# A change to a kernel

A Trainium2 kernel in Tile. Each change is traced through the code before it is run; then its result is given, and at the end why.

## The inputs

From the reference program:

~~~python
D_MODEL = 1024
BATCH = 1
SEQ = 128
DEPTH = 2
DEC_BATCH = 1
DEC_SEQ = 256
PAST_LEN = 128
GRID_W = 64
WIN_H = 8
WIN_W = 16
HEAD_DIM = 64
ATTN_WIDTH = D_MODEL // 2
N_HEADS = ATTN_WIDTH // HEAD_DIM
SGU_WIDTH = D_MODEL // 4
SGU_GROUPS = 4
SGU_GROUP_DIM = SGU_WIDTH // SGU_GROUPS
CHUNK = 128
FNET_WIDTH = D_MODEL // 4
FNET_GROUPS = 4
FNET_GROUP_DIM = FNET_WIDTH // FNET_GROUPS
N_BRANCH = 3
D_FF = 2816
N_MOD = 9
Q_BLOCK = 128
IN_SPLITS = [ATTN_WIDTH, 2 * ATTN_WIDTH, 3 * ATTN_WIDTH, 3 * ATTN_WIDTH + SGU_WIDTH,
             3 * ATTN_WIDTH + 2 * SGU_WIDTH, 3 * ATTN_WIDTH + 2 * SGU_WIDTH + FNET_WIDTH]
IN_COLS = IN_SPLITS[-1] + N_BRANCH * D_MODEL
MOD_SCALE = 0.3
RMS_EPS = 1e-6
NEG_INF = -1e30
kernel_name = 'hybrid_natten_sgu_fnet_macaron_step'
_drawn_inputs = setup_inputs
def setup_inputs(seed: int = 0) -> dict:
    key = jax.random.key(seed)
    ks = jax.random.split(key, 24)
    def nrm(k, shape, s):
        return jax.random.normal(k, shape, jnp.float32) * s
    return {
        'x_prompt': nrm(ks[0], (BATCH, SEQ, D_MODEL), 1.0),
        'x_sample': nrm(ks[1], (DEC_BATCH, DEC_SEQ, D_MODEL), 1.0),
        'cache_k': nrm(ks[2], (DEC_BATCH, DEPTH, PAST_LEN, N_HEADS, HEAD_DIM), 1.0),
        'cache_v': nrm(ks[3], (DEC_BATCH, DEPTH, PAST_LEN, N_HEADS, HEAD_DIM), 1.0),
        'c': nrm(ks[4], (DEC_BATCH, D_MODEL), 1.0),
        'c_ctx': nrm(ks[5], (D_MODEL,), 1.0),
        'w_mod': nrm(ks[6], (DEPTH, D_MODEL, N_MOD * D_MODEL), MOD_SCALE * D_MODEL ** -0.5),
        'b_mod': nrm(ks[7], (DEPTH, N_MOD * D_MODEL), 0.02),
        'g_norm': 1.0 + nrm(ks[8], (DEPTH, 3, D_MODEL), 0.02),
        'ffn_w_gate': nrm(ks[9], (DEPTH, 2, D_MODEL, D_FF), D_MODEL ** -0.5),
        'ffn_w_up': nrm(ks[10], (DEPTH, 2, D_MODEL, D_FF), D_MODEL ** -0.5),
        'ffn_w_down': nrm(ks[11], (DEPTH, 2, D_FF, D_MODEL), D_FF ** -0.5),
        'w_in': nrm(ks[12], (DEPTH, D_MODEL, IN_COLS), D_MODEL ** -0.5),
        'b_gate': nrm(ks[13], (DEPTH, N_BRANCH, D_MODEL), 0.02),
        'rpb': nrm(ks[14], (DEPTH, N_HEADS, 2 * WIN_H - 1, 2 * WIN_W - 1), 0.1),
        'sgu_norm': 1.0 + nrm(ks[15], (DEPTH, SGU_WIDTH), 0.02),
        'sgu_w': nrm(ks[16], (DEPTH, SGU_GROUPS, CHUNK, CHUNK), CHUNK ** -0.5),
        'sgu_b': nrm(ks[17], (DEPTH, SGU_GROUPS, CHUNK), 0.02),
        'p_attn': nrm(ks[18], (DEPTH, ATTN_WIDTH, D_MODEL), ATTN_WIDTH ** -0.5),
        'p_sgu': nrm(ks[19], (DEPTH, SGU_WIDTH, D_MODEL), SGU_WIDTH ** -0.5),
        'p_fnet': nrm(ks[20], (DEPTH, FNET_WIDTH, D_MODEL), FNET_WIDTH ** -0.5),
        'w_out': nrm(ks[21], (DEPTH, D_MODEL, D_MODEL), D_MODEL ** -0.5),
        'g_final': 1.0 + nrm(ks[22], (D_MODEL,), 0.02),
    }
def setup_inputs(seed=0):
    import zlib
    import numpy as np
    out = dict(_drawn_inputs(seed))
    spreads = {}
    factors = {'cache_k': 5.329,
     'cache_v': 4.448,
     'g_norm': 2.833,
     'b_gate': 8.0,
     'rpb': 64.0,
     'sgu_norm': 8.0,
     'sgu_b': 8.0,
     'g_final': 7.76}
    for name, (base, spread) in spreads.items():
        noise = np.random.default_rng([zlib.crc32(name.encode()), seed]).standard_normal(out[name].shape)
        drawn = base * np.exp(spread * noise) if base else spread * noise
        out[name] = __import__('jax').numpy.asarray(drawn.astype(out[name].dtype))
    for name, factor in factors.items():
        out[name] = (out[name] * factor).astype(out[name].dtype)
    return out
~~~

## The kernel

This version passes the check below. Parts that the changes do not touch are left out, as marked.

~~~python
from collections import deque
from contextlib import ExitStack
import numpy as np
import concourse.bass as bass
import concourse.tile as tile
from concourse import mybir
from concourse._compat import with_exitstack
F32 = mybir.dt.float32
F32R = mybir.dt.float32r
I32 = mybir.dt.int32
AF = mybir.ActivationFunctionType
ALU = mybir.AluOpType
AX = mybir.AxisListType
DM = 1024
NL = 2
DFF = 2816
NF = DFF // 128
NT = 384
# ... lines 19 to 35 left out
):
    nc = tc.nc
    PE, ACT, DVE, POOL, SP = nc.tensor, nc.scalar, nc.vector, nc.gpsimd, nc.sync
    const = ctx.enter_context(tc.tile_pool(name="const", bufs=1))
    hp = ctx.enter_context(tc.tile_pool(name="hp", bufs=1))
    zp = ctx.enter_context(tc.tile_pool(name="zp", bufs=1))
    rawp = ctx.enter_context(tc.tile_pool(name="rawp", bufs=2))
    hlp = ctx.enter_context(tc.tile_pool(name="hlp", bufs=NB))
    tmp = ctx.enter_context(tc.tile_pool(name="tmp", bufs=5))
    small = ctx.enter_context(tc.tile_pool(name="small", bufs=2))
    ps_mm = ctx.enter_context(tc.tile_pool(name="ps_mm", bufs=4, space=bass.MemoryType.PSUM))
    ps_a = ctx.enter_context(tc.tile_pool(name="ps_a", bufs=3, space=bass.MemoryType.PSUM))
    ps_m = ctx.enter_context(tc.tile_pool(name="ps_m", bufs=1, space=bass.MemoryType.PSUM))
# ... lines 49 to 52 left out
        return ps_a.tile([128, 512], F32, tag="a", name=name)
    def t384(name="t"):
        return tmp.tile([128, NT], F32, tag="t", name=name)
# ... lines 56 to 63 left out
    prow = [tmp.tile([128, 128], F32, tag="t", name=f"prow{l}") for l in range(NL)]
# ... lines 65 to 67 left out
    modt = [const.tile([128, 9, 8, 2], F32, name=f"modt{l}") for l in range(NL)]
# ... lines 69 to 85 left out
    def cond_setup():
        ps = abank("cT")
        pe_T(ps[:, 0:16], crow)
        th = small.tile([128, 16], F32, tag="cth", name="cth")
        ACT.activation(out=th, in_=ps[:, 0:16], func=AF.Tanh, scale=0.5)
        sl = small.tile([128, 16], F32, tag="csl", name="csl")
        DVE.scalar_tensor_tensor(out=sl, in0=th, scalar=1.0, in1=ps[:, 0:16], op0=ALU.add, op1=ALU.mult)
        for i in range(2):
            DVE.tensor_scalar(out=condT[:, :, i], in0=sl[:, 8 * i:8 * i + 8], scalar1=0.5, scalar2=None,
                              op0=ALU.mult)
    def pcol_setup(l):
        ps = abank("pT")
        pe_T(ps[:, 0:128], prow[l])
        DVE.tensor_copy(pcol[l], ps[:, 0:128])
        DVE.tensor_scalar(out=hbg[l], in0=pcol[l][:, 96:120], scalar1=0.5, scalar2=None, op0=ALU.mult)
    pending = []
    def flush():
# ... lines 103 to 112 stand in the diff
        for kk in range(2):
            for j in range(4):
                PE.matmul(acc[32 * j:32 * j + 32, 0:256], lhsT=condT[:, 2 * cc + kk, :],
                          rhs=raw[:, kk, j * 256:(j + 1) * 256],
                          start=(cc == 0 and kk == 0), stop=(cc == 3 and kk == 1))
        if cc == 3:
            flush()
            accs = small.tile([128, 256], F32, tag="accs", name="accs", bufs=1)
            ACT.copy(accs, acc[:, 0:256])
            def fin():
                ps = abank("msel")
                for t in range(2):
                    PE.matmul(ps[:, t * 8:t * 8 + 8], lhsT=accs[:, t * 128:(t + 1) * 128], rhs=sel,
                              start=True, stop=True)
                pv = ps[:, 0:16].rearrange("p (t j i) -> p t j i", t=2, j=4)
                mo = modt[l][:, seg].rearrange("p (j t) i -> p t j i", t=2)
                bo = pcol[l][:, seg * 8:seg * 8 + 8].rearrange("p (j t) -> p t j", t=2)
                for t in range(2):
                    DVE.tensor_tensor(out=mo[:, t], in0=pv[:, t],
                                      in1=bo[:, t].unsqueeze(2).to_broadcast([128, 4, 2]), op=ALU.add)
            pending.append(fin)
    modq = deque()
    mod_left = deque()
    def mod_half(pool, l, seg, hf):
        raws = {}
        accs = {}
        def load(cc):
            raws[cc] = pool.tile([128, 2, 512], F32, tag="mraw", name="mraw", bufs=2)
            c0 = seg * 1024 + hf * 512
            POOL.dma_start(out=raws[cc], in_=w_mod[l][cc * 256:(cc + 1) * 256, c0:c0 + 512]
                         .rearrange("(k p) m -> p k m", p=128))
        def mac(k, i):
            if k == 0 and i == 0:
                accs["d"] = pool.tile([128, 2, 512], F32, tag="macc", name="macc", bufs=1)
            acc = accs["d"]
            if k == 0:
                DVE.tensor_scalar(out=acc[:, i], in0=raws[0][:, 0], scalar1=condT[:, 0, i:i + 1], scalar2=None,
                                  op0=ALU.mult)
            else:
                DVE.scalar_tensor_tensor(out=acc[:, i], in0=raws[k // 2][:, k % 2], scalar=condT[:, k, i:i + 1],
                                         in1=acc[:, i], op0=ALU.mult, op1=ALU.add)
        def fin1():
            ps = ps_m.tile([128, 512], F32, tag="m", name="modacc")
            for i in range(2):
                for q in range(2):
                    j = 2 * i + q
                    PE.matmul(ps[32 * j:32 * j + 32, 0:256], lhsT=ones,
                              rhs=accs["d"][:, i, q * 256:(q + 1) * 256], start=True, stop=True)
            a = small.tile([128, 256], F32, tag="accs", name="accs", bufs=1)
            ACT.copy(a, ps[:, 0:256])
            accs["s"] = a
        def fin2():
# ... lines 165 to 168 left out
            mo = modt[l][:, seg, 4 * hf:4 * hf + 4, :].rearrange("p (q t) i -> p t i q", t=2)
            b0 = seg * 8 + 4 * hf
            bo = pcol[l][:, b0:b0 + 4].rearrange("p (q t) -> p t q", t=2)
            for t in range(2):
                DVE.tensor_tensor(out=mo[:, t], in0=ps[:, 4 * t:4 * t + 4].rearrange("p (i q) -> p i q", i=2),
                                  in1=bo[:, t].unsqueeze(1).to_broadcast([128, 2, 2]), op=ALU.add)
        ops = [lambda: (load(0), load(1))]
        for k in range(8):
            ops.append(lambda k=k: mac(k, 0))
            ops.append(lambda k=k: (mac(k, 1), load(k // 2 + 2) if k % 2 == 1 and k < 5 else None))
        return ops, fin1, fin2
    mod_done = set()
    mod_fin = []
    def mod_start(pool, half):
        ops, fin1, fin2 = mod_half(pool, *half)
# ... lines 184 to 199 stand in the diff
                    continue
                else:
                    return
            op = modq.popleft()
            if op is not None:
                op()
    def mod_need(pool, l, seg):
        while not ((l, seg, 0) in mod_done and (l, seg, 1) in mod_done):
            if modq:
                op = modq.popleft()
                if op is not None:
                    op()
            elif mod_fin:
                mod_fin.pop()()
            else:
                mod_start(pool, mod_left.popleft())
    def mod_close():
        while modq:
            modq_op = modq.popleft()
            if modq_op is not None:
                modq_op()
        while mod_fin:
            mod_fin.pop()()
    mod_raws = {}
    def mod_load(pool, l, seg, q):
        raw = pool.tile([128, 8, 256], F32, tag="st", name="rawm")
        c0 = seg * 1024 + q * 256
        SP.dma_start(out=raw, in_=w_mod[l][:, c0:c0 + 256].rearrange("(k p) m -> p k m", p=128))
        mod_raws[l, seg, q] = raw
    def mod_cols(l, seg, q):
        raw = mod_raws.pop((l, seg, q))
        acc = ps_m.tile([128, 512], F32, tag="m", name="modacc")
        for k in (0, 2, 4, 6, 1, 3, 5, 7):
            j = k // 2
            PE.matmul(acc[32 * j:32 * j + 32, 0:256], lhsT=condT[:, k, :], rhs=raw[:, k, :],
                      start=(k % 2 == 0), stop=(k % 2 == 1))
        accs = small.tile([128, 256], F32, tag="accs", name="accs", bufs=1)
        ACT.copy(accs, acc[:, 0:256])
        ps = abank("msel")
        for t in range(2):
            PE.matmul(ps[:, 2 * t:2 * t + 2], lhsT=accs[:, t * 128:(t + 1) * 128], rhs=sel2, start=True, stop=True)
        b0 = seg * 8 + 2 * q
        DVE.tensor_tensor(out=modt[l][:, seg, 2 * q:2 * q + 2, :],
                          in0=ps[:, 0:4].rearrange("p (t i) -> p t i", t=2),
                          in1=pcol[l][:, b0:b0 + 2].unsqueeze(2).to_broadcast([128, 2, 2]), op=ALU.add)
    hT = [hp.tile([128, NT], F32, name=f"h{m}") for m in range(ND)]
    st = {}
    def square_acc(m):
        if m == 0:
            a = tmp.tile([128, NT], F32, tag="ssqa", name="ssqa", bufs=1)
            ACT.activation(out=a, in_=hT[m], func=AF.Square)
            st["acc"] = a
        else:
            s = t384("sq")
            ACT.activation(out=s, in_=hT[m], func=AF.Square)
            DVE.tensor_tensor(out=st["acc"], in0=st["acc"], in1=s, op=ALU.add)
    def rstd_tok():
        ps = abank("ssq")
# ... lines 258 to 261 left out
        DVE.tensor_scalar(out=v, in0=ps[:, 0:3], scalar1=1.0 / DM, scalar2=EPS, op0=ALU.mult, op1=ALU.add)
# ... lines 263 to 265 left out
    def norm_scale(l, n, ks=slice(0, 8)):
        if ks.start == 0:
            st["s"] = small.tile([128, 8, 2], F32, tag="sg", name="sg")
        s = st["s"]
        g = pcol[l][:, 72 + 8 * n + ks.start:72 + 8 * n + ks.stop]
        DVE.scalar_tensor_tensor(out=s[:, ks], in0=modt[l][:, 3 * n + 1, ks], scalar=1.0,
                                 in1=g.unsqueeze(2).to_broadcast([128, ks.stop - ks.start, 2]),
                                 op0=ALU.add, op1=ALU.mult)
    def hs_tile(l, n, m):
        if m == 0:
            st["hs"] = ([], [])
        s, sh = st["s"], modt[l][:, 3 * n, m, :]
        hi = zp.tile([128, NX], F32R, tag=f"zh{m}", name=f"xh{m}")
        for (a, b, i) in RG:
            ACT.activation(out=hi[:, a:b], in_=hT[m][:, a:b], func=AF.Copy, scale=s[:, m, i:i + 1])
        ACT.copy(hi[:, NT:NX], sh)
        lo = zp.tile([128, NX], F32R, tag=f"zl{m}", name=f"xl{m}")
        for (a, b, i) in RG:
            DVE.scalar_tensor_tensor(out=lo[:, a:b], in0=hT[m][:, a:b], scalar=s[:, m, i:i + 1],
                                     in1=hi[:, a:b].bitcast(F32), op0=ALU.mult, op1=ALU.subtract)
        DVE.tensor_tensor(out=lo[:, NT:NX], in0=sh, in1=hi[:, NT:NX].bitcast(F32), op=ALU.subtract)
        st["hs"][0].append(hi)
        st["hs"][1].append(lo)
    def rstd_row(r):
# ... lines 290 to 293 left out
        st["rb"] = tmp.tile([128, NT], F32, tag="rbs", name="rbs", bufs=1)
        ACT.copy(st["rb"], rb[:, 0:NT])
    def norm_z(l, n, ks):
# ... lines 297 to 300 left out
        def mul(k):
            t = ts[k] = t384("zt")
            if k % 4 == 3:
                for (a, b, i) in RG:
                    DVE.scalar_tensor_tensor(out=t[:, a:b], in0=hT[k][:, a:b], scalar=s[:, k, i:i + 1],
                                             in1=rb[:, a:b], op0=ALU.mult, op1=ALU.mult)
            else:
                DVE.tensor_tensor(out=t, in0=hT[k], in1=rb, op=ALU.mult)
        mul(ks[0])
        for n_, k in enumerate(ks):
            t = ts[k]
            sh = modt[l][:, 3 * n, k, :]
# ... lines 313 to 316 left out
            else:
                u = t384("zu")
                for (a, b, i) in RG:
                    ACT.activation(out=u[:, a:b], in_=t[:, a:b], func=AF.Identity,
                                   scale=s[:, k, i:i + 1], bias=sh[:, i:i + 1])
                ACT.copy(hi[:, 0:NT], u)
# ... lines 323 to 325 left out
            if k % 4 == 3:
                for (a, b, i) in RG:
                    DVE.scalar_tensor_tensor(out=lo[:, a:b], in0=t[:, a:b], scalar=sh[:, i:i + 1],
                                             in1=hi[:, a:b].bitcast(F32), op0=ALU.add, op1=ALU.subtract)
            else:
                DVE.tensor_tensor(out=lo[:, 0:NT], in0=u, in1=hi[:, 0:NT].bitcast(F32), op=ALU.subtract)
            st["z"][0].append(hi[:, 0:NT])
            st["z"][1].append(lo[:, 0:NT])
    def resid(m, ps, gate, nxt):
# ... lines 335 to 343 stand in the diff
            for i, ps in zip(ids, pss):
                mm3(ps[:, 0:NX], wk(i, k), xk(st["hs"], k), k == 0, k == ND - 1)
            if k == 2:
                r = rstd_tok()
# ... lines 348 to 354 left out
    def raw_fin(ps, x):
        b = small.tile([128, 2], F32, tag="rawb", name="rawb")
        DVE.tensor_copy(b, ps[:, NT:NX])
        DVE.tensor_tensor(out=x, in0=ps[:, 0:NT], in1=st["rb"], op=ALU.mult)
        for (a, c_, i) in RG:
            DVE.tensor_scalar(out=x[:, a:c_], in0=x[:, a:c_], scalar1=b[:, i:i + 1], scalar2=None, op0=ALU.add)
    def split(dst_pool, u, tag, shape=None, bufs=None):
        shape = shape or [128, NT]
        hi = dst_pool.tile(shape, F32R, tag=tag + "h", name=tag + "h")
        ACT.copy(hi, u)
        lo = dst_pool.tile(shape, F32R, tag=tag + "l", name=tag + "l")
        DVE.tensor_tensor(out=lo, in0=u, in1=hi.bitcast(F32), op=ALU.subtract)
        return hi, lo
    class Chunk:
        def __init__(self, shape, loads):
            self.shape, self.loads, self.raw = shape, loads, None
        def get(self):
            if self.raw is None:
                flat = rawp.tile([128, 2048], F32, tag="raw", name="raw")
                k, n = self.shape
                self.raw = flat[:, 0:k * n].rearrange("p (k n) -> p k n", k=k)
                for (k0, k1, src) in self.loads:
                    SP.dma_start(out=self.raw[:, k0:k1, :], in_=src.rearrange("(k p) m -> p k m", p=128))
            return self.raw
# ... lines 379 to 384 stand in the diff
            it = items[nsplit[0]]
            raw = it["chunk"].get()
            k0, k1, n0, n1 = it["view"]
            v = raw[:, k0:k1, n0:n1]
# ... lines 389 to 393 left out
            ACT.copy(wh, v)
# ... lines 395 to 397 left out
    def add_item(chunk, view):
        items.append({"chunk": chunk, "view": view})
        return len(items) - 1
    def add_unit(fn, ids=()):
        units.append((list(ids), fn))
    def mm3(ps, w, x, first, last):
        (wh, wl), (xh, xl) = w, x
        PE.matmul(ps, lhsT=wh, rhs=xh, start=first, stop=False)
        PE.matmul(ps, lhsT=wh, rhs=xl, start=False, stop=False)
        PE.matmul(ps, lhsT=wl, rhs=xh, start=False, stop=last)
    def mm3t(ps, x, w, first, last):
        (wh, wl), (xh, xl) = w, x
        PE.matmul(ps, lhsT=xh, rhs=wh, start=first, stop=False)
        PE.matmul(ps, lhsT=xh, rhs=wl, start=False, stop=False)
        PE.matmul(ps, lhsT=xl, rhs=wh, start=False, stop=last)
# ... lines 413 to 415 left out
    def xk(x, k):
        return x[0][k], x[1][k]
    def ffn(l, f, n, nxt, first=False):
        S = {}
        def open_pool():
            S["es"] = ExitStack()
            S["pool"] = S["es"].enter_context(tc.tile_pool(name="ffn", bufs=1))
# ... lines 423 to 443 stand in the diff
                pss = [mmbank() for _ in ids]
                pl = st["startpool"]
                for q in range(4):
                    mod_load(pl, l, 3 * n + 1, q)
# ... lines 448 to 464 left out
        def first_joint(ids):
            def run():
                pss = raw_joint(ids, l, n)
                xs = []
                for ps in pss:
                    x = t384("gx")
                    raw_fin(ps, x)
                    xs.append(x)
# ... lines 473 to 476 left out
        def joint(ids, evs):
            def run():
                pss = [mmbank() for _ in ids]
# ... lines 480 to 486 left out
        def single(i, m, ev):
            def run():
# ... lines 489 to 493 left out
                pop()
            return run
        for mp in range(NF // 2):
# ... lines 497 to 501 left out
            if mp == 0 and first:
                add_unit(start_joint(ig + iu), ig + iu)
            elif mp == 0:
                holds.add(ig[0] + 4)
                add_unit(first_joint(ig), ig)
                S["ju"] = iu
            elif mp == 1 and not first:
# ... lines 509 to 517 left out
        def down(i, m, kb, nk):
            def run():
# ... lines 520 to 524 left out
                for k in range(nk):
                    mm3(ps[:, 0:NT], wk(i, k), (S["hh"][kb + k], S["hl"][kb + k]),
                        kb + k == 0, kb + k == NF - 1)
                flush()
                if kb + nk == NF:
                    resid(m, ps, S["gate"], nxt)
                if m < 6:
                    pop()
            return run
        def gate():
            mod_need(S["pool"], l, 3 * n + 2)
            if nxt is not None:
                mod_need(S["pool"], nxt[0], 3 * nxt[1])
# ... lines 538 to 544 stand in the diff
        for mp in range(4):
            for (kb, nk) in ((0, 8), (8, 8), (16, 6)):
                cd = Chunk((nk, 256), [(0, nk, ffn_w_down[l, f][kb * 128:(kb + nk) * 128,
                                                                mp * 256:mp * 256 + 256])])
                for e in range(2):
# ... lines 550 to 555 left out
    def mixer(l, nxt):
        S = {}
        fills = deque()
        att = deque()
        def P(shape, dt, tag):
            return S["pool"].tile(shape, dt, tag=tag, name=tag)
# ... lines 562 to 579 stand in the diff
            for e in range(2):
                off = rpb.offset + l * 8 * 465 + (5 - e) * 31 - 48
                POOL.dma_start(out=rb[64 * e:64 * e + 64],
                               in_=bass.AP(rpb.tensor, off, [[1, 64], [465, 8], [1, 219]]))
            S["rb"] = rb
            wsr = tmp.tile([128, 4, 128], F32, tag="ws", name="wsr", bufs=1)
            POOL.dma_start(out=wsr, in_=sgu_w[l].rearrange("g p q -> p g q"))
            S["wsr"] = wsr
            d = P([128, 1536], F32, "D")
# ... lines 589 to 594 left out
            S["sgn"] = P([128, 256], F32, "g10")
            bsb = S["bsb"] = P([128, 2, 128], F32, "g11")
# ... lines 597 to 600 left out
            vc = P([128, 512], F32, "vc")
            POOL.dma_start(out=vc, in_=cache_v[0, l].rearrange("t h d -> t (h d)"))
            S["vc"] = vc
        def ws_T():
# ... lines 605 to 607 left out
            S["wsT"] = P([128, 4, 128], F32, "pt")
            DVE.tensor_copy(S["wsT"], ps.rearrange("p (g q) -> p g q", g=4))
            kc = tmp.tile([128, 512], F32, tag="ws", name="kc", bufs=1)
            POOL.dma_start(out=kc, in_=cache_k[0, l].rearrange("t h d -> t (h d)"))
            S["kc"] = kc
        def tm(c0, ev):
            ids = []
            for kh in range(2):
                ck = Chunk((4, 512), [(0, 4, w_in[l][kh * 512:(kh + 1) * 512, c0:c0 + 512])])
                for half in range(2):
                    ids.append(add_item(ck, (2 * half, 2 * half + 2, 0, 512)))
            def mk(j, i):
                def run():
                    if j == 0:
                        S["tm"] = [mmbank() for _ in range(3)]
# ... lines 623 to 636 left out
        def fm(c0, ncols, ev, skip=0):
            for cc in range(skip, ncols // 256):
                ck = Chunk((8, 256), [(0, 8, w_in[l][:, c0 + cc * 256:c0 + cc * 256 + 256])])
                for e in range(2):
                    i = add_item(ck, (0, 8, e * 128, e * 128 + 128))
                    def run(i=i, m=2 * cc + e):
# ... lines 643 to 649 left out
        def gelu2(x, out, n):
            x2 = t384("gx2")[:, 0:n]
            ACT.activation(out=x2, in_=x, func=AF.Square)
            w = t384("gw")[:, 0:n]
            DVE.tensor_scalar(out=w, in0=x2, scalar1=0.044715, scalar2=1.0, op0=ALU.mult, op1=ALU.add)
            DVE.tensor_tensor(out=w, in0=w, in1=x, op=ALU.mult)
            th = t384("gth")[:, 0:n]
            ACT.activation(out=th, in_=w, func=AF.Tanh, scale=GC)
            DVE.scalar_tensor_tensor(out=out, in0=th, scalar=1.0, in1=x, op0=ALU.add, op1=ALU.mult)
        def ev_vf(pss):
            S["fv"] = P([128, 3, 512], F32, "A")
            vs, f = S["fv"][:, :, 0:256], S["fv"][:, :, 256:512]
            ss = small.tile([128, 3], F32, tag="vss", name="vss")
            for t in range(3):
                ACT.copy(f[:, t], pss[t][:, 256:512])
            xs = [pss[t][:, 0:256] for t in range(3)]
            ws = [t384("gx2")[:, 0:256] for t in range(3)]
            for w, x in zip(ws, xs):
                ACT.activation(out=w, in_=x, func=AF.Square)
            for w, x in zip(ws, xs):
                DVE.tensor_scalar(out=w, in0=w, scalar1=0.044715, scalar2=1.0, op0=ALU.mult, op1=ALU.add)
                DVE.tensor_tensor(out=w, in0=w, in1=x, op=ALU.mult)
            for w in ws:
                ACT.activation(out=w, in_=w, func=AF.Tanh, scale=GC)
            for t in range(3):
                DVE.scalar_tensor_tensor(out=vs[:, t], in0=ws[t], scalar=1.0, in1=xs[t], op0=ALU.add, op1=ALU.mult)
            for t in range(3):
                ACT.activation(out=ws[t], in_=vs[:, t], func=AF.Square, accum_out=ss[:, t:t + 1])
            va = small.tile([128, 3], F32, tag="vva", name="vva")
            DVE.tensor_scalar(out=va, in0=ss, scalar1=0.25 / 256, scalar2=EPS, op0=ALU.mult, op1=ALU.add)
            vr = small.tile([128, 3], F32, tag="vrs", name="vrs")
            POOL.tensor_tensor(out=vr, in0=va, in1=mhalf[:, 0:3], op=ALU.pow)
            DVE.tensor_scalar(out=vr, in0=vr, scalar1=0.5, scalar2=None, op0=ALU.mult)
            for t in range(3):
                DVE.scalar_tensor_tensor(out=vs[:, t], in0=vs[:, t], scalar=vr[:, t:t + 1], in1=S["sgn"],
                                         op0=ALU.mult, op1=ALU.mult)
            for m in range(2):
                att.append(lambda m=m: fnet1(m))
            for m in range(2):
                att.append(lambda m=m: fnet2(m))
        def fnet1(m):
# ... lines 691 to 697 left out
            for q in range(2):
                x = P([128, NT], F32, f"ob{m}{'hl'[q]}")
                ACT.copy(x[:, 0:128], pa[:, q * 128:(q + 1) * 128])
                DVE.tensor_copy(x[:, 128:384], pb[:, q * 256:(q + 1) * 256])
                S["fx", m, q] = x
        def fnet2(m):
# ... lines 704 to 706 left out
            S.setdefault("oc", []).append(split(S["pool"], ps[:, 0:NT], f"oc{m}"))
        def ev_us(m, ps):
            if m == 0:
                S["u"] = P([128, 2, NT], F32, "B")
# ... lines 711 to 716 stand in the diff
            for gt in range(2):
                ps = abank("sg")
                for t in range(3):
                    for e in range(2):
# ... lines 721 to 723 left out
                mx = t384("sgm")
                DVE.tensor_tensor(out=mx.rearrange("p (t q) -> p t q", t=3),
                                  in0=ps[:, 0:NT].rearrange("p (t q) -> p t q", t=3),
                                  in1=S["bsb"][:, gt].unsqueeze(1).to_broadcast([128, 3, 128]), op=ALU.add)
                DVE.scalar_tensor_tensor(out=mx, in0=S["u"][:, gt], scalar=0.5, in1=mx,
                                         op0=ALU.mult, op1=ALU.mult)
                S["ob"].append(split(S["pool"], mx, f"ob{gt}"))
        def bias_build():
            tb = P([128, 8, 6, 64], F32, "tb")
            POOL.memset(tb, NEG)
            for hh in range(0, 8, 2):
                ps = abank("rev")
                PE.matmul(ps[:, 0:438], lhsT=rev, rhs=S["rb"][:, hh:hh + 2, :], start=True, stop=True)
                pv = ps[:, 0:438].rearrange("p (h x) -> p h x", h=2)
                for s in range(6):
                    DVE.copy_predicated(tb[:, hh:hh + 2, s, :], win.unsqueeze(1).to_broadcast([128, 2, 64]),
                                        pv[:, :, 31 * s:31 * s + 64])
            S["tb"] = tb
        def kc_T():
# ... lines 743 to 745 left out
            S["kcT"] = P([128, 4, 128], F32, "kcT")
            ACT.copy(S["kcT"], ps.rearrange("p (j q) -> p j q", j=4))
        def ev_q(m, ps):
            ACT.copy(S["q"][m], ps[:, 0:NT])
        def ev_k(m, ps):
            if m == 0:
                S["k"] = [P([128, NT], F32, f"k{j}") for j in range(4)]
            ACT.copy(S["k"][m], ps[:, 0:NT])
            if m == 0:
                att.append(kc_T)
                att.append(bias_build)
            if m == 3:
                att.append(k_out)
        def k_out():
# ... lines 760 to 762 left out
            ko = tmp.tile([128, 512], F32, tag="ws", name="ko", bufs=1)
            DVE.tensor_copy(ko, ps)
            POOL.dma_start(out=new_k[0, l].rearrange("t h d -> t (h d)"), in_=ko)
        def ev_v(pss):
            S["v"] = P([128, 3, 512], F32, "v")
            for t in range(3):
                ACT.copy(S["v"][:, t], pss[t])
            POOL.dma_start(out=new_v[0, l].rearrange("t h d -> t (h d)"), in_=S["v"][:, 0])
            plan_attention()
        def rows(h):
            return slice(64 * (h % 2), 64 * (h % 2) + 64)
        def s_sample(h, qt):
            q0 = 128 + qt * 128
            ps = abank("S")
            PE.matmul(ps[:, 0:256], lhsT=S["q"][h // 2][rows(h), q0:q0 + 128],
                      rhs=S["k"][h // 2][rows(h), 128:384], start=True, stop=True)
            PE.matmul(ps[:, 256:384], lhsT=S["q"][h // 2][rows(h), q0:q0 + 128],
                      rhs=S["kcT"][rows(h), h // 2], start=True, stop=True)
            sc = t384("sc")
            tb = S["tb"][:, h].rearrange("p s k -> p (s k)")
            DVE.scalar_tensor_tensor(out=sc[:, 0:256], in0=ps[:, 0:256], scalar=0.125,
                                     in1=tb[:, (2 - 2 * qt) * 64:(2 - 2 * qt) * 64 + 256],
                                     op0=ALU.mult, op1=ALU.add)
            ACT.activation(out=sc[:, 256:384], in_=ps[:, 256:384], func=AF.Copy, scale=0.125)
            mx = small.tile([128, 1], F32, tag="mx", name="mx")
            DVE.reduce_max(out=mx, in_=sc, axis=AX.X)
            nm = small.tile([128, 1], F32, tag="nm", name="nm")
            DVE.tensor_scalar(out=nm, in0=mx, scalar1=-1.0, scalar2=None, op0=ALU.mult)
            sm = small.tile([128, 1], F32, tag="sm", name="sm")
            ACT.activation(out=sc, in_=sc, func=AF.Exp, bias=nm, accum_out=sm)
            rs = small.tile([128, 1], F32, tag="rs", name="rs")
            DVE.reciprocal(rs, sm)
            DVE.tensor_scalar(out=sc, in0=sc, scalar1=rs, scalar2=None, op0=ALU.mult)
            S["p", h, qt] = sc
        def t_sample(h, qt):
            sc = S.pop(("p", h, qt))
            ps = abank("pT")
            for j in range(3):
                pe_T(ps[:, j * 128:(j + 1) * 128], sc[:, j * 128:(j + 1) * 128])
            if qt == 0:
                S["pt", h] = S["pool"].tile([128, 3, 256], F32, tag=("B", "pt")[h % 2], name="pt")
            ACT.copy(S["pt", h][:, :, qt * 128:(qt + 1) * 128], ps[:, 0:384].rearrange("p (j q) -> p j q", j=3))
        def pv_sample(h):
            pt = S.pop(("pt", h))
# ... lines 807 to 810 left out
            for j in range(3):
                lhsT = S["v"][:, 1 + j, hs] if j < 2 else S["vc"][:, hs]
                PE.matmul(ps[rows(h), 0:256], lhsT=lhsT, rhs=pt[:, j], start=(j == 0), stop=(j == 2))
            if h % 2 == 1:
                j = h // 2
                ACT.copy(S["oa"][j][0][:, 128:384], ps[:, 0:256])
                DVE.tensor_tensor(out=S["oa"][j][1][:, 128:384], in0=ps[:, 0:256],
                                  in1=S["oa"][j][0][:, 128:384].bitcast(F32), op=ALU.subtract)
        def s_prompt(hg):
            ps = abank("Sp")
            for e in range(4):
                h = 2 * e + hg
                PE.matmul(ps[:, e * 128:(e + 1) * 128], lhsT=S["q"][h // 2][rows(h), 0:128],
                          rhs=S["k"][h // 2][rows(h), 0:128], start=True, stop=True)
            pv3 = ps.rearrange("p (e k) -> p e k", e=4)
            mx = small.tile([128, 4], F32, tag="mx4", name="mx4")
            DVE.reduce_max(out=mx, in_=pv3, axis=AX.X)
# ... lines 828 to 834 stand in the diff
            rs = small.tile([128, 4], F32, tag="rs4", name="rs4")
            DVE.reciprocal(rs, sm)
            DVE.tensor_tensor(out=pr, in0=pr, in1=rs.unsqueeze(2).to_broadcast([128, 4, 128]), op=ALU.mult)
            S["pp", hg] = pr
        def t_prompt(hg):
            pr = S.pop(("pp", hg))
# ... lines 841 to 850 stand in the diff
                PE.matmul(ps[rows(h), e * 128:(e + 1) * 128],
                          lhsT=S["v"][:, 0, h * 64:(h + 1) * 64], rhs=ppt[:, e], start=True, stop=True)
            pv3 = ps[rows(hg)].rearrange("p (e q) -> p e q", e=4)
            oh, ol = S["oahl"]
            ACT.copy(oh[rows(hg), :, 0:128], pv3)
            DVE.tensor_tensor(out=ol[rows(hg), :, 0:128], in0=pv3, in1=oh[rows(hg), :, 0:128].bitcast(F32),
                              op=ALU.subtract)
        def plan_attention():
            oah, oal = P([128, 4, NT], F32R, "R"), P([128, 4, NT], F32R, "A")
            S["oahl"] = (oah, oal)
            S["oa"] = [(oah[:, j], oal[:, j]) for j in range(4)]
            order = [(h, qt) for h in range(8) for qt in range(2)]
            stages = [lambda h=h, qt=qt: s_sample(h, qt) for h, qt in order]
            trans = [lambda h=h, qt=qt: t_sample(h, qt) for h, qt in order]
            for hg in range(2):
# ... lines 866 to 882 stand in the diff
                S["q"] = [P([128, NT], F32, f"q{j}") for j in range(4)]
                pss = raw_joint(ids, l, 1)
                loads()
                norm_z(l, 1, [4, 5, 6, 7])
                for m, ps in enumerate(pss):
                    raw_fin(ps, S["q"][m])
                att.append(ws_T)
# ... lines 890 to 892 left out
        holds.add(iq[0] + 4)
# ... lines 894 to 899 left out
        def ev_gate(br):
            def ev(m, ps):
                th = S["pool"].tile([128, NT], F32, tag=((f"q{m}" if m < 4 else f"k{m - 4}") if br == 0 else f"g{br}{m % 2}"), name="gth")
                ACT.activation(out=th, in_=ps[:, 0:NT], func=AF.Tanh, scale=0.5,
                               bias=hbg[l][:, br * 8 + m:br * 8 + m + 1])
                S["g", br, m] = th
# ... lines 906 to 919 left out
        def proj_bc(mp):
# ... lines 921 to 923 left out
            def run():
                wh, wl = items[i]["w"]
                for e in range(2):
# ... lines 927 to 929 left out
                    for br, src, k0 in ((1, S["ob"], 0), (2, S["oc"], 2)):
# ... lines 931 to 933 left out
                        ys.append(ps)
                    if m == 0:
                        S["acc"] = P([128, 4, NT], F32, "D")
                    elif m == 4:
                        S["acc45"] = P([128, 2, NT], F32, "acc45")
                    elif m == 6:
                        S["acc67"] = P([128, 2, NT], F32, "acc67")
                    acc = S["acc"][:, m] if m < 4 else S["acc45"][:, m - 4] if m < 6 else S["acc67"][:, m - 6]
                    DVE.scalar_tensor_tensor(out=acc, in0=S.pop(("g", 1, m)), scalar=1.0, in1=ys[0][:, 0:NT],
                                             op0=ALU.add, op1=ALU.mult)
                    t = t384("yc")
                    DVE.scalar_tensor_tensor(out=t, in0=S.pop(("g", 2, m)), scalar=1.0, in1=ys[1][:, 0:NT],
                                             op0=ALU.add, op1=ALU.mult)
                    DVE.tensor_tensor(out=acc, in0=acc, in1=t, op=ALU.add)
# ... lines 948 to 957 left out
        def drain():
            while att:
                att.popleft()()
            while fills:
                fills.popleft()()
# ... lines 963 to 965 left out
            DVE.tensor_scalar(out=g, in0=modt[l][:, 5], scalar1=0.5, scalar2=None, op0=ALU.mult)
            S["gate"] = g
            norm_scale(*nxt)
        add_unit(drain)
        def proj_a(mp):
# ... lines 971 to 973 left out
            def run():
                wh, wl = items[i]["w"]
                for e in range(2):
# ... lines 977 to 981 left out
                    t = t384("ya")
                    DVE.scalar_tensor_tensor(out=t, in0=S.pop(("g", 0, m)), scalar=1.0, in1=ps[:, 0:NT],
                                             op0=ALU.add, op1=ALU.mult)
                    DVE.tensor_tensor(out=t, in0=t, in1=S.pop(("acc", m)), op=ALU.add)
                    hi = P([128, NT], F32R, ("ob0h", "ob0l", "ob1h", "ob1l", "oc0h", "oc0l", "oc1h", "oc1l")[m])
                    ACT.copy(hi, t)
                    if m == 0:
                        S["ml"] = P([128, ND, NT], F32R, "tb")
                    lo = S["ml"][:, m]
                    DVE.tensor_tensor(out=lo, in0=t, in1=hi.bitcast(F32), op=ALU.subtract)
                    S["mixh"].append(hi)
                    S["mixl"].append(lo)
# ... lines 994 to 997 left out
        for mp in range(4):
            ck = Chunk((8, 256), [(0, 8, w_out[l][:, mp * 256:mp * 256 + 256])])
            ids = [add_item(ck, (0, 8, e * 128, e * 128 + 128)) for e in range(2)]
            def run(ids=ids, m0=2 * mp):
                pss = [mmbank() for _ in ids]
# ... lines 1003 to 1005 left out
                for e, ps in enumerate(pss):
                    resid(m0 + e, ps, S["gate"], nxt)
# ... lines 1008 to 1015 left out
    def load_x():
        es = st["startes"] = ExitStack()
        pl = st["startpool"] = es.enter_context(tc.tile_pool(name="st", bufs=9))
        xp = pl.tile([128, 1024], F32, tag="xp", name="xp", bufs=1)
# ... lines 1020 to 1025 left out
        for t in range(3):
            sq = pl.tile([128, 1024], F32, tag="xsq", name="xsq", bufs=1)
            ACT.activation(out=sq, in_=xt[t], func=AF.Square, accum_out=ss[:, t:t + 1])
        v = small.tile([128, 3], F32, tag="var", name="var")
        DVE.tensor_scalar(out=v, in0=ss, scalar1=1.0 / DM, scalar2=EPS, op0=ALU.mult, op1=ALU.add)
        r = st["r0"] = small.tile([128, 3], F32, tag="rstd", name="rstd")
        POOL.tensor_tensor(out=r, in0=v, in1=mhalf[:, 0:3], op=ALU.pow)
        for m in range(ND):
            ps = mmbank("xT")
            for t in range(3):
# ... lines 1036 to 1042 stand in the diff
        pcol_setup(1)
        POOL.dma_start(out=win, in_=k_win)
        POOL.dma_start(out=rev, in_=k_rev)
    add_unit(prologue)
    mod_left.extend((l, sg, hf) for l in range(NL) for sg in range(9) for hf in range(2) if l or sg > 1)
    ffn(0, 0, 0, (0, 1), first=True)
# ... lines 1049 to 1053 left out
    def final():
        r = rstd_tok()
        banks = [[mmbank("y0"), mmbank("y1")], [mmbank("y2"), mmbank("y3")], [abank("y4"), abank("y5")]]
        for m in range(ND):
            y = t384("y")
            DVE.tensor_scalar(out=y, in0=hT[m], scalar1=pcol[0][:, 120 + m:121 + m], scalar2=None, op0=ALU.mult)
            for t in range(3):
                pe_T(banks[t][m // 4][:, (m % 4) * 128:(m % 4) * 128 + 128], y[:, t * 128:(t + 1) * 128])
        for t in range(3):
            for q in range(2):
                o = rawp.tile([128, 512], F32, tag="raw", name="yo")
                if q == 0:
                    DVE.tensor_scalar(out=o, in0=banks[t][q], scalar1=r[:, t:t + 1], scalar2=None, op0=ALU.mult)
                else:
                    ACT.activation(out=o, in_=banks[t][q], func=AF.Copy, scale=r[:, t:t + 1])
                dst = y_prompt[0] if t == 0 else y_sample[0, (t - 1) * 128:t * 128]
                SP.dma_start(out=dst[:, q * 512:(q + 1) * 512], in_=o)
    add_unit(final)
    for ids, fn in units:
        if ids:
            ensure(ids[-1] + 1)
# ... lines 1075 to 1080 stand in the diff
_OUTS = [((1, 128, 1024), 'float32'), ((1, 256, 1024), 'float32'),
         ((1, 2, 128, 8, 64), 'float32'), ((1, 2, 128, 8, 64), 'float32')]
def _constants():
    ident = np.eye(128, dtype=np.float32)
    sel = np.zeros((128, 8), np.float32)
# ... lines 1086 to 1107 left out
def kernel(**inputs):
# ... lines 1109 to 1116 left out
    for name, a in srcs:
        arrays[f"in_{name}_dram"] = a
        args.append(nc.dram_tensor(f"in_{name}_dram", a.shape, _mybir.dt.from_np(a.dtype), kind="ExternalInput").ap())
    for i, (shape, dtype) in enumerate(_OUTS):
        dt = _mybir.dt.from_np(_np.dtype(dtype))
        args.append(nc.dram_tensor(f"out_{i}_dram", shape, dt, kind="ExternalOutput").ap())
# ... lines 1123 to 1126 left out
~~~

## The check

Each version is built for the chip and then run in the instruction-level simulator with its race detector on. The run must end, and the outputs must be finite and agree with the reference within bounds. A version can fail by a data race, a semaphore race, a deadlock, NaN or inf, wrong values, a read of memory that it has not written, or a refusal by the build. The simulator fills memory that was never written with NaN and refuses most reads of bytes that still belong to an earlier tile. Tile gives a tile its slot at its first write; tiles of one tag take their slots in the order in which the code first writes them, while other ready work may be reordered; a deadlock over slots is found when the kernel is built.

## Change 1, to the kernel above

~~~diff
--- before.py
+++ after.py
@@ -103,10 +103,13 @@
         while pending:
             pending.pop(0)()
     modacc = {}
-    def mod_chunk(l, seg, cc):
-        raw = rawp.tile([128, 2, 1024], F32, tag="raw", name="rawm")
+    mod_rawc = {}
+    def mod_chunk_load(l, seg, cc):
+        raw = mod_rawc[l, seg, cc] = rawp.tile([128, 2, 1024], F32, tag="raw", name="rawm")
         SP.dma_start(out=raw, in_=w_mod[l][cc * 256:(cc + 1) * 256, seg * 1024:(seg + 1) * 1024]
                      .rearrange("(k p) m -> p k m", p=128))
+    def mod_chunk(l, seg, cc):
+        raw = mod_rawc.pop((l, seg, cc))
         if cc == 0:
             modacc[0] = ps_m.tile([128, 512], F32, tag="m", name="modacc")
         acc = modacc[0]
@@ -184,16 +187,15 @@
         modq.extend(ops[:4])
         modq.append(lambda: [f() for f in (mod_fin and [mod_fin.pop()] or [])])
         modq.extend(ops[4:])
-        modq.extend([None] * 3)
-        modq.append(fin1)
-        def later():
+        modq.extend([None] * 2)
+        def last():
             fin2()
             mod_done.add(half)
-        modq.append(lambda: mod_fin.append(later))
+        modq.append(lambda: (fin1(), mod_fin.append(last)))
     def mod_pop(pool, n, left):
         for j in range(n):
             if not modq:
-                if mod_left and left - j >= 24:
+                if mod_left and left - j >= 22:
                     mod_start(pool, mod_left.popleft())
                 elif mod_fin:
                     mod_fin.pop()()
@@ -335,9 +337,9 @@
         for (a, b, i) in RG:
             DVE.scalar_tensor_tensor(out=hT[m][:, a:b], in0=ps[:, a:b], scalar=gate[:, m, i:i + 1],
                                      in1=hT[m][:, a:b], op0=ALU.mult, op1=ALU.add)
-        square_acc(m)
+        later.append(lambda: square_acc(m))
         if nxt is not None:
-            hs_tile(*nxt, m)
+            later.append(lambda: hs_tile(*nxt, m))
     def raw_joint(ids, l, n):
         pss = [abank("raw") for _ in ids]
         for k in range(ND):
@@ -379,6 +381,7 @@
     items = []
     units = []
     holds = set()
+    later = []
     nsplit = [0]
     def ensure(n):
         while nsplit[0] < min(n, len(items)) and nsplit[0] not in holds:
@@ -423,21 +426,21 @@
         S["left"] = 3 * (44 - (4 if first else 6) + 18)
         mod_done.update((0, sg, hf) for sg in range(2) for hf in range(2))
         def pop():
-            mod_pop(S["pool"], 3, S["left"])
+            later.append(lambda left=S["left"]: mod_pop(S["pool"], 3, left))
             S["left"] -= 3
         S["hh"], S["hl"] = [None] * NF, [None] * NF
         if not first:
             add_unit(open_pool)
         def ev_g(m, ps):
-            th = t384("th")
-            ACT.activation(out=th, in_=ps[:, 0:NT], func=AF.Tanh, scale=0.5)
             a = S["pool"].tile([128, NT], F32, tag=f"ga{m % 2}", name="ga")
-            DVE.scalar_tensor_tensor(out=a, in0=th, scalar=1.0, in1=ps[:, 0:NT], op0=ALU.add, op1=ALU.mult)
+            ACT.activation(out=a, in_=ps[:, 0:NT], func=AF.Silu)
             S["a", m] = a
         def ev_u(m, ps):
             u = t384("hu")
             DVE.tensor_tensor(out=u, in0=S.pop(("a", m)), in1=ps[:, 0:NT], op=ALU.mult)
-            S["hh"][m], S["hl"][m] = split(S["pool"], u, f"f{m}")
+            def fin():
+                S["hh"][m], S["hl"][m] = split(S["pool"], u, f"f{m}")
+            later.append(fin)
         def start_joint(ids):
             def run():
                 rstd_row(st["r0"])
@@ -538,7 +541,7 @@
                 mod_need(S["pool"], nxt[0], 3 * nxt[1] + 1)
             flush()
             g = small.tile([128, 8, 2], F32, tag="gq", name="gq")
-            DVE.tensor_scalar(out=g, in0=modt[l][:, 3 * n + 2], scalar1=0.25, scalar2=None, op0=ALU.mult)
+            DVE.tensor_scalar(out=g, in0=modt[l][:, 3 * n + 2], scalar1=0.5, scalar2=None, op0=ALU.mult)
             S["gate"] = g
             if nxt is not None:
                 norm_scale(*nxt)
@@ -562,18 +565,20 @@
         def afill(n=1):
             for _ in range(n):
                 if att:
-                    att.popleft()()
+                    later.append(att.popleft())
                 elif fills:
-                    fills.popleft()()
+                    later.append(fills.popleft())
         def start():
             S["es"] = ExitStack()
             S["pool"] = S["es"].enter_context(tc.tile_pool(name="mix", bufs=1))
+            segs = []
             for sg in (5, 6, 7):
                 due = [hf for hf in range(2) if (l, sg, hf) in mod_left]
                 for hf in due:
                     mod_left.remove((l, sg, hf))
                 if due:
-                    fills.extend(mc(l, sg))
+                    segs.append(sg)
+            S["fills"] = mc(l, *segs)
         add_unit(start)
         def loads():
             rb = P([128, 8, 219], F32, "R")
@@ -711,6 +716,7 @@
             gelu2(ps[:, 0:NT], S["u"][:, m], NT)
             if m == 1:
                 att.append(sgu)
+                fills.extend(S["fills"])
         def sgu():
             vs = S["fv"][:, :, 0:256]
             S["ob"] = []
@@ -828,7 +834,7 @@
             nm = small.tile([128, 4], F32, tag="nm4", name="nm4")
             DVE.tensor_scalar(out=nm, in0=mx, scalar1=-0.125, scalar2=None, op0=ALU.mult)
             sm = small.tile([128, 4], F32, tag="sm4", name="sm4")
-            pr = tmp.tile([128, 4, 128], F32, tag="ws", name="pr", bufs=1)
+            pr = S["pool"].tile([128, 4, 128], F32, tag=("wsp", "A2")[hg], name="pr") if False else tmp.tile([128, 4, 128], F32, tag="ws", name="pr", bufs=1)
             for e in range(4):
                 ACT.activation(out=pr[:, e], in_=pv3[:, e], func=AF.Exp, bias=nm[:, e:e + 1], scale=0.125,
                                accum_out=sm[:, e:e + 1])
@@ -841,10 +847,10 @@
             ps = abank("ppT")
             for e in range(4):
                 pe_T(ps[:, e * 128:(e + 1) * 128], pr[:, e])
-            S["ppt"] = S["pool"].tile([128, 4, 128], F32, tag="B", name="prt")
-            ACT.copy(S["ppt"], ps.rearrange("p (e q) -> p e q", e=4))
+            S["ppt", hg] = S["pool"].tile([128, 4, 128], F32, tag=("B", "pt")[hg], name="prt")
+            ACT.copy(S["ppt", hg], ps.rearrange("p (e q) -> p e q", e=4))
         def pv_prompt(hg):
-            ppt = S.pop("ppt")
+            ppt = S.pop(("ppt", hg))
             ps = abank("pvp")
             for e in range(4):
                 h = 2 * e + hg
@@ -866,17 +872,17 @@
                 stages.append(lambda hg=hg: s_prompt(hg))
                 trans.append(lambda hg=hg: t_prompt(hg))
             n = len(stages)
-            for u in range(n + 2):
+            for u in range(n + 4):
                 def step(u=u):
-                    w = u - 2
+                    w = u - 4
                     if 0 <= w < 16 and w % 2 == 1:
                         pv_sample(w // 2)
                     if 16 <= w < 18:
                         pv_prompt(w - 16)
                     if u < n:
                         stages[u]()
-                    if 0 <= u - 1 < n:
-                        trans[u - 1]()
+                    if 0 <= u - 2 < n:
+                        trans[u - 2]()
                 att.append(step)
         def q_joint(ids):
             def run():
@@ -1036,7 +1042,13 @@
                 pe_T(ps[:, t * 128:(t + 1) * 128], xt[t][:, m * 128:(m + 1) * 128])
             DVE.tensor_copy(hT[m], ps[:, 0:NT])
     def mc(l, *segs):
-        return [lambda l=l, s=s, q=q: mod_chunk(l, s, q) for s in segs for q in range(4)]
+        todo = [(l, s, q) for s in segs for q in range(4)]
+        def step(i):
+            if i:
+                mod_chunk(*todo[i - 1])
+            if i < len(todo):
+                mod_chunk_load(*todo[i])
+        return [lambda i=i: step(i) for i in range(len(todo) + 1)]
     def prologue():
         load_x()
         pcol_setup(0)
@@ -1075,6 +1087,8 @@
         fn()
         if ids:
             ensure(ids[-1] + 1 + NB)
+        while later:
+            later.pop(0)()
 _INS = ['x_prompt', 'x_sample', 'cache_k', 'cache_v', 'c', 'c_ctx', 'w_mod', 'b_mod', 'g_norm',
         'ffn_w_gate', 'ffn_w_up', 'ffn_w_down', 'w_in', 'b_gate', 'rpb', 'sgu_norm', 'sgu_w', 'sgu_b',
         'p_attn', 'p_sgu', 'p_fnet', 'w_out', 'g_final']
~~~

### Trace

1. Hunks in order.
- `mod_chunk` is split into `mod_chunk_load` (writes a `rawp` tile, tag "raw", 2 slots) and the matmuls, linked by `mod_rawc`.
- `mod_start`: one `None` fewer, `fin1` and the `mod_fin` append merged, threshold 24 to 22.
- `resid`: `square_acc` and `hs_tile` go to `later`.
- `later = []` is added, and drained at the end of each unit.
- ffn: `pop` deferred, Tanh form replaced by `AF.Silu`, `split` deferred, gate 0.25 to 0.5.
- mixer: `afill` deferred, fills queued from `ev_us`.
- prompt attention: `pr` stays in tag "ws", `ppt` gets tags "B"/"pt".
- attention pipeline lags: transposes 1 to 2, pv 2 to 4.
- `mc` becomes a load-ahead list.

2. Silu scaling. Old: `th = tanh(x/2)`, `a = (th+1)*x`, which is 2·silu(x). With the gate at 0.25 the product is 0.5·silu·up. New: `a` = silu(x), gate 0.5, the same product. Does another place carry the old factor? The printed users of the ffn gate are `ev_g` and the gate unit, both changed; the bodies at lines 448-464 and 473-476 are left out. The Trainium skill's ScalarE page lists Silu among the activation functions. ScalarE reads PSUM or an SBUF `gx` tile and writes SBUF, which is legal. The mixer's 0.5 belongs to its own Tanh gates and is unchanged.

3. Closures in `later`. `resid`'s lambdas capture `m` and `nxt`, parameters of that call; `ev_u`'s `fin` captures its own `m` and `u`; `pop` binds `left=S["left"]` as a default before the decrement. None is a loop variable. The old inner function `later` in `mod_start` is renamed `last`, so it does not shadow the list. `while later: later.pop(0)()` runs after `fn()` and `ensure`, before the next unit, on every unit.

4. Consumers of deferred work. `S["hh"][m]` is read in `down`, a later unit than the one with `ev_u`. `hs_tile(*nxt, 7)` runs at the end of the last resid unit; `raw_joint` reads `st["hs"]` in the next ffn's or mixer's unit. `rstd_tok` in `final` is likewise a later unit than `square_acc(7)`. `norm_scale` for `nxt` runs in the gate unit or in `drain`, ahead of resid. `hs_tile` writes zh/zl tags, which no down matmul reads. A deferred `mod_pop` needs its pool open; `if m < 6: pop()` keeps the last pop several units from the end of the ffn. The close itself is in left-out lines.

5. tmp tag "t", 5 slots. `u` of `ev_u` now lives to the end of the unit. `first_joint`, with two gates, takes 2 `gx` tiles; a joint of two gates and two ups takes `hu0` and `hu1`, and no `gx`. The removed `th` lowers the pressure. Both splits follow with no further "t" tile needed first by the printed code. This closes.

6. `mod_start` count. `ops` has 1 + 16 = 17 entries. Queue: 4 + 1 + 13 + 2 + 1 = 21, plus one pop of `mod_fin`, 22, the new threshold. "macc" has one slot: the next half's mac(0,0) follows `fin1` of the earlier half in code. "accs" has one slot: the earlier half's fin2 is popped after `ops[:4]` of the next half, well before the next `fin1`. Closed by `modq.append(lambda: [f() ...])`.

7. `mc`. With two segments, todo has 8 entries and 9 steps. Step 0 loads (s0,0). Step 4 runs mod_chunk(s0,3), then loads (s1,0). Step 8 runs mod_chunk(s1,3) and loads nothing. Each key is written one step before its `pop`. With no segments there is one empty step. Can the held `rawm` starve weight chunks? One `rawm` is live between steps; the other slot serves Chunks, and `ensure` walks items in order, so each printed mixer chunk is fully split before the next one's `get`. Inside a step the matmuls that free the old tile come before the next load. Nothing waits in a circle in the printed lines. Any direct call of `mod_chunk` elsewhere would miss its key; none is printed.

8. Are the fills always consumed? `fills.extend(S["fills"])` happens at `ev_us` m == 1; `drain` empties `att`, then `fills`, before `modt[l][:, 5]` is read. The flush for the last `fin` would stand in lines 963-965, left out; the earlier version queued the same pending `fin` there. Deferred items cannot remain for `drain`, since `later` is emptied at each unit end.

9. Attention pipeline, n = 18, u from 0 to 21. t_sample(h,0) is at u = 2h+2, pv_sample(h) at u = 2h+5. Tag of h=2 ("B"): first write at u=6; the previous user h=0 is read at u=5. h=7 ("pt"): first write u=16; h=5 read at u=15. t_prompt(0), "B", at u=18; h=6 read at u=17. t_prompt(1), "pt", at u=19; pv_sample(7) also at u=19 but first in the step. pv_prompt(0) and (1) at u=20 and 21, the last step. All ordered.

10. "sc" tiles: stage u allocates, transpose at u+2, so three are live within a step and two between steps. A `proj_bc` unit's `yc` needs one at a time more, 3 of 5. Fits.

11. `pr`, tag "ws", one slot. s_prompt(0) writes at u=16, s_prompt(1) at u=17, while t_prompt(0) reads pr(0) at u=18, later in code. Is that a slot deadlock? The Exp into pr(1) must wait for the transposes of pr(0). Those transposes need pr(0), normalized already, and an "a" bank. Bank order from u=17: a possible pv bank, Sp(1), pT for t_sample(7,1), then ppT(0). Even if the pv bank (its allocation is left out) stays held until pv_sample(7), and Sp(1) is held by the waiting Exp, the third bank goes to pT, is freed by a ready `ACT.copy` into the existing pt tile, and goes to ppT(0). Neither that copy nor the transposes depend on pr(1).

12. So the transposes run as ready work ahead of the waiting Exp, pr(0) is released, and pr(1) proceeds. No cycle is formed, since the waiting activation can be passed by other ready work. Small tags mx4, nm4, sm4, rs4 have two slots, enough for both groups. Between u=17 and u=18, other units may run; their accumulators sit in `mmbank`, and a `fin` would only need the third bank in turn.

13. Late readers. "v" and "vc" are read two steps later than before; no printed tile takes those tags within the mixer. "tb" is taken by `S["ml"]` only in proj_a, after `drain`. q and k tags are taken by the branch-0 gates; the stages that read q and k keep their index in `att`, so their pace is unchanged. `ppt` keys are written at 18 and 19, popped at 20 and 21.

14. Weighing. The riskiest access is the first write of pr(1) before the read of pr(0) in code; it closes because `pe_T` of pr(0) depends on nothing behind the waiting Exp and a third bank is available. Second is the `rawm` held across units, closed by matmuls before load in `step`. The forecast is that the version passes, with residual risk of a slot deadlock in unseen lines.

Verdict before the run: it passes the check (chance of passing: 77 in 100).

### Result

The version deadlocked.

~~~text
DeadlockException: Deadlock detected!
Tile pr_4834 (needed by I-4835, InstActivation from kernel.py::839) is waiting for a slot of tag 'ws' of pool 'tmp' (bufs=1); all of that tag's slots are held by pr_4775.
Tile ppT_4880 (needed by I-4881, InstMatmult from kernel.py::85) is waiting for a slot of tag 'a' of pool 'ps_a' (bufs=3); all of that tag's slots are held by Sp_4824, pT_4842, pv_4820.
Tile raw_4967 (needed by I-4968, InstDMACopy from kernel.py::379) is waiting for a slot of tag 'raw' (without tag= or offset=, a tile's tag is its name) of pool 'rawp' (bufs=2); all of that tag's slots are held by raw_4874, rawm_3809.
If the tiles on a line above must be live at the same time, raise bufs= for their tag or give some of them another tag.
  line 1137, in kernel: with _tile.TileContext(nc) as tc:
~~~

## Why change 1 failed

Another version passed the same check. Against the failing version (the hunks that bear on the fault; 9 others are left out):

~~~diff
--- before.py
+++ after.py
@@ -834,16 +836,21 @@
             nm = small.tile([128, 4], F32, tag="nm4", name="nm4")
             DVE.tensor_scalar(out=nm, in0=mx, scalar1=-0.125, scalar2=None, op0=ALU.mult)
             sm = small.tile([128, 4], F32, tag="sm4", name="sm4")
-            pr = S["pool"].tile([128, 4, 128], F32, tag=("wsp", "A2")[hg], name="pr") if False else tmp.tile([128, 4, 128], F32, tag="ws", name="pr", bufs=1)
+            if hg == 0:
+                pr = tmp.tile([128, 4, 128], F32, tag="ws", name="pr", bufs=1)
+            else:
+                pr = P([128, 4, 128], F32, "tb")
             for e in range(4):
                 ACT.activation(out=pr[:, e], in_=pv3[:, e], func=AF.Exp, bias=nm[:, e:e + 1], scale=0.125,
                                accum_out=sm[:, e:e + 1])
+            S["pp", hg] = (pr, sm)
+        def n_prompt(hg):
+            pr, sm = S["pp", hg]
             rs = small.tile([128, 4], F32, tag="rs4", name="rs4")
             DVE.reciprocal(rs, sm)
             DVE.tensor_tensor(out=pr, in0=pr, in1=rs.unsqueeze(2).to_broadcast([128, 4, 128]), op=ALU.mult)
-            S["pp", hg] = pr
         def t_prompt(hg):
-            pr = S.pop(("pp", hg))
+            pr, _ = S.pop(("pp", hg))
             ps = abank("ppT")
             for e in range(4):
                 pe_T(ps[:, e * 128:(e + 1) * 128], pr[:, e])
~~~

The message gives a slot cycle at the end of attention. At u=16 `s_prompt(0)` fills `pr` (pr_4775), the only "ws" slot. At u=17 the code writes, in order, `pv_sample(6)` (pv_4820), `s_prompt(1)` (Sp_4824, pr_4834) and `t_sample(7,1)` (pT_4842). `t_prompt(0)`, the last reader of pr_4775, comes at u=18 and needs a fourth "a" bank.

None of the three comes free. Sp_4824 waits for I-4835, the Exp into pr_4834, which waits for pr_4775. pv_4820 is evacuated only under `if h % 2 == 1`, so by `pv_sample(7)` at u=19. pT_4842 waits for its `ACT.copy`, written after that Exp; likely the copy is stuck behind it on the same engine, which the message does not name. The rule is the message's: one "ws" slot, three "a" slots.

The passing kernel also wrote pr(1) before `t_prompt(0)`. There `w = u - 2` ran `pv_sample(7)` at u=17 ahead of `s_prompt(1)`, and the pT copy stood at u=16, so only Sp(1) held a bank at ppT.

The repair's `pr = P([128, 4, 128], F32, "tb")` for hg 1 cures it: the Exp no longer waits for pr_4775. `tb`'s last reader is `s_sample` at u=15. The raw_4967 line is likely a consequence.

On a chip. The build stops while the instructions are being ordered, so no program exists and nothing reaches a chip.

The trace in hindsight. Steps 11 and 12 met the real cycle and dismissed it. Step 11 counted the banks correctly, pv held to `pv_sample(7)`, Sp(1), then pT, and then took pT to be "freed by a ready `ACT.copy`". That copy follows the blocked `ACT.activation(out=pr[:, e], ...)` on the same engine. That ready work may be reordered does not promise that it passes an instruction waiting for a slot; step 12's "No cycle is formed" rested on that alone. Step 14 repeats the error in "a third bank is available". Code order showed it: with lag 2 the pT copy of u=17 falls after the Exp, and with lag 4 the pv bank outlives u=18, so three banks are taken when ppT asks.

Step 7 asked whether a held `rawm` can starve weight chunks, but never followed `elif fills`: fills run only when `att` is empty, so a tile loaded before `plan_attention` can stay for all of attention. The message shows rawm_3809 doing so; whether it alone would stop a build is not run.

To carry over. When a pipeline's lags grow, recount every slot tag at the step where a one-slot tile is rewritten before its last read in code order. Under `tc.manual_schedule()`, free no bank by an instruction that the code places after the blocked one on the same engine.
